# A change to a kernel

A Trainium2 kernel in Tile for eight cores. Each change is traced through the code before it is run; then its result is given, and at the end why.

## The inputs

From the reference program:

~~~python
D_MODEL = 1024
BATCH = 1
SEQ = 2048
DEPTH = 1
D_MIX = 2 * D_MODEL
D_ATT = D_MIX // 2
ATT_HEAD_DIM = 64
ATT_HEADS = D_ATT // ATT_HEAD_DIM
ATT_STEPS = 128
DILATIONS = (1, 4, 16)
D_SSM = D_MIX - D_ATT
SSM_HEAD_DIM = 64
SSM_HEADS = D_SSM // SSM_HEAD_DIM
SSM_GROUPS = 2
SSM_STATE = 128
CONV_WIDTH = 4
CHUNK = 128
D_CONV = D_SSM + 2 * SSM_GROUPS * SSM_STATE
D_IN_PROJ = 4 * D_ATT + D_SSM + D_CONV + SSM_HEADS
SPLITS = (D_ATT, 2 * D_ATT, 3 * D_ATT, 4 * D_ATT, 4 * D_ATT + D_SSM, 4 * D_ATT + D_SSM + D_CONV)
NORM_EPS = 1e-5
kernel_name = 'hybrid_dilated_attn_ssd_block'
_drawn_inputs = setup_float32
def setup_float32(seed: int = 0) -> dict:
    key = jax.random.key(0)
    ks = jax.random.split(key, 14)
    beta = (8.0 * DEPTH) ** -0.25
    f32 = jnp.float32
    x = jax.random.normal(ks[0], (BATCH, SEQ, D_MODEL), f32)
    col_scale = np.ones((D_IN_PROJ,), np.float32)
    col_scale[2 * D_ATT:3 * D_ATT] = beta
    col_scale[4 * D_ATT + D_SSM:4 * D_ATT + 2 * D_SSM] = beta
    w_in = jax.random.normal(ks[1], (DEPTH, D_MODEL, D_IN_PROJ), f32) * (D_MODEL ** -0.5) * jnp.asarray(col_scale)
    conv_w = jax.random.normal(ks[2], (DEPTH, CONV_WIDTH, D_CONV), f32) * (CONV_WIDTH ** -0.5)
    conv_b = 0.02 * jax.random.normal(ks[3], (DEPTH, D_CONV), f32)
    dt0 = jnp.exp(jax.random.uniform(ks[4], (DEPTH, SSM_HEADS), f32, math.log(1e-3), math.log(1e-1)))
    dt_bias = dt0 + jnp.log(-jnp.expm1(-dt0))
    a_log = jnp.log(jax.random.uniform(ks[5], (DEPTH, SSM_HEADS), f32, 1.0, 16.0))
    d_skip = 1.0 + 0.1 * jax.random.normal(ks[6], (DEPTH, SSM_HEADS), f32)
    att_norm_g = 1.0 + 0.1 * jax.random.normal(ks[7], (DEPTH, D_ATT), f32)
    ssm_norm_g = 1.0 + 0.1 * jax.random.normal(ks[8], (DEPTH, D_SSM), f32)
    w_out = jax.random.normal(ks[9], (DEPTH, D_MIX, D_MODEL), f32) * (D_MIX ** -0.5) * beta
    ln_g = 1.0 + 0.1 * jax.random.normal(ks[10], (DEPTH, D_MODEL), f32)
    ln_b = 0.02 * jax.random.normal(ks[11], (DEPTH, D_MODEL), f32)
    return {'x': x, 'w_in': w_in, 'conv_w': conv_w, 'conv_b': conv_b, 'dt_bias': dt_bias,
            'a_log': a_log, 'd_skip': d_skip, 'att_norm_g': att_norm_g, 'ssm_norm_g': ssm_norm_g,
            'w_out': w_out, 'ln_g': ln_g, 'ln_b': ln_b}
def setup_float32(seed=0):
    import zlib
    import numpy as np
    out = dict(_drawn_inputs(seed))
    spreads = {}
    factors = {'conv_b': 3.806, 'ln_b': 2.849, 'd_skip': 2.683}
    for name, (base, spread) in spreads.items():
        noise = np.random.default_rng([zlib.crc32(name.encode()), seed]).standard_normal(out[name].shape)
        drawn = base * np.exp(spread * noise) if base else spread * noise
        out[name] = __import__('jax').numpy.asarray(drawn.astype(out[name].dtype))
    for name, factor in factors.items():
        out[name] = (out[name] * factor).astype(out[name].dtype)
    return out
def setup_inputs():
    return {k: jnp.asarray(v).astype(jnp.bfloat16) for k, v in setup_float32(0).items()}
~~~

## The kernel

This version passes the check below. Parts that the changes do not touch are left out, as marked.

~~~python
import numpy as np
import ml_dtypes
import concourse.bass as bass
from concourse import mybir
from concourse.libnrt import ArmIdentity, get_dma_mask_from_physical
BF = mybir.dt.bfloat16
F32 = mybir.dt.float32
ACTF = mybir.ActivationFunctionType
OP = mybir.AluOpType
DIL = (1, 4, 16)
ALPHA = 2.0 ** 0.25
EPS = 1e-5
NPBF = ml_dtypes.bfloat16
GS = {1: 32, 4: 10, 16: 4}
NG = {1: 4, 4: 13, 16: 32}
G0 = {1: 13, 4: 17, 16: 30}
def input_shard_spec():
    return {}
def _split3(v):
    v = np.asarray(v, np.float32)
    hi = v.astype(NPBF).astype(np.float32)
    mid = (v - hi).astype(NPBF).astype(np.float32)
    lo = (v - hi - mid).astype(NPBF).astype(np.float32)
    return hi, mid, lo
def _tables():
    p = np.arange(128)
    ident = np.eye(128)
    tri = (p[:, None] <= p[None, :]).astype(np.float32)
    ones = np.ones((128, 128))
# ... lines 30 to 45 left out
    for H in range(2):
# ... lines 47 to 71 left out
def kernel(tc, ins, outs):
    nc = tc.nc
    x, w_in, w_out, out = ins["x"], ins["w_in"], ins["w_out"], outs[0]
# ... lines 75 to 81 left out
    pid = nc.partition_id()
    GROUPS = [list(range(8))]
    by_logical = {ArmIdentity(i, n=128).logical: ArmIdentity(i, n=128) for i in range(128)}
    from contextlib import ExitStack
    with ExitStack() as st:
        cp = st.enter_context(tc.sbuf_pool(name="cp", bufs=1))
        ps = st.enter_context(tc.psum_pool(name="ps", bufs=6))
        pj = st.enter_context(tc.psum_pool(name="pj", bufs=2))
        wk = st.enter_context(tc.sbuf_pool(name="wk", bufs=2))
        early = ExitStack()
        ep = early.enter_context(tc.sbuf_pool(name="ep", bufs=1))
        def bank(dt=F32, shape=(128, 512)):
            return ps.tile(list(shape), dt, tag="ps", name="psb")
        def pbank():
            return pj.tile([128, 512], F32, tag="pj", name="pjb")
        HS = (slice(0, 64), slice(64, 128))
        S512 = lambda c: slice(c * 512, (c + 1) * 512)
        wo = cp.tile([128, 16, 1024], BF, name="wo")
        xT = [wo[:, 4 * c:4 * c + 4, :].rearrange("p a (b f) -> p (a b) f", b=2) for c in range(4)]
        offs = {"q": pid * 128, "k": pid * 128 + 1024, "v": pid * 128 + 2048,
                "xs": pid * 128 + 5120, "za": pid * 128 + 3072, "zs": pid * 128 + 4096}
        wt = {n: ep.tile([128, 8, 128], BF, name=f"w_{n}") for n in offs}
        wbc = ep.tile([128, 8, 66], BF, name="wbc")
        def load_w(n, eng=None):
            (eng or nc.scalar).dma_start(out=wt[n][:], in_=w_in[0, :, bass.ds(offs[n], 128)].rearrange("(k p) c -> p k c", p=128))
        def load_x(c, eng=None, k0=0, k1=8):
            (eng or nc.sync).dma_start_transpose(out=xT[c][:, k0:k1, :], in_=x[0, c * 512:(c + 1) * 512, k0 * 128:k1 * 128])
        load_x(0)
        load_w("q")
        load_w("k")
        load_x(1)
        bcoff = (pid & 4) * 32 + (pid & 1) * 64 + (pid & 2) * 128
        nc.scalar.dma_start(out=wbc[:, :, 0:64], in_=w_in[0, :, bass.ds(bcoff + 6144, 64)].rearrange("(k p) c -> p k c", p=128))
        nc.scalar.dma_start(out=wbc[:, :, 64:66], in_=w_in[0, :, bass.ds(pid * 2 + 6656, 2)].rearrange("(k p) c -> p k c", p=128))
        zero = ep.tile([128, 512], BF, name="zero")
        nc.vector.memset(zero[:], 0.0)
        def warm(n, src):
            p = bank()
            for _ in range(n):
                nc.tensor.matmul(p[:], src[:, 0:128], src[:], start=True, stop=True)
        warm(25, zero)
        base = ep.tile([128, 448], F32, name="base")
        sm = cp.tile([128, 3, 2], BF, name="sm")
        for i, n in enumerate(("dt_bias", "a_log", "d_skip")):
            nc.gpsimd.dma_start(out=sm[:, i, :], in_=ins[n][0:1, bass.ds(pid * 2, 2)].to_broadcast([128, 2]))
        scol = cp.tile([128, 6], F32, name="scol")
        nc.gpsimd.dma_start(out=scol[:], in_=t_scol[bass.ds(pid, 1), :, :].rearrange("a p f -> p (a f)"))
        nc.gpsimd.dma_start(out=base[:], in_=t_base[:])
        consts = cp.tile([128, 512], BF, name="consts")
        nc.gpsimd.dma_start(out=consts[:], in_=t_const[:])
        ident, tri, gmask, ones = (consts[:, i * 128:(i + 1) * 128] for i in range(4))
        load_w("v"); load_w("xs", nc.sync)
        prm = cp.tile([32, 128], BF, name="prm")
        nc.vector.memset(prm[:], 0.0)
        prmb = ep.tile([1, 2, 128], BF, name="prmb")
        cw, cb = ins["conv_w"], ins["conv_b"]
        def load_prm():
            for i, (o, n, at) in enumerate(((pid * 128, 128, 0), (bcoff + 1024, 64, 0), (bcoff + 1024, 64, 64))):
                row = 0 if i == 0 else 4
                nc.gpsimd.dma_start(out=prm[row:row + 4, at:at + n], in_=cw[0, :, bass.ds(o, n)])
                nc.gpsimd.dma_start(out=prmb[:, row // 4, at:at + n], in_=cb[:, bass.ds(o, n)])
            nc.gpsimd.dma_start(out=prm[10:18, :], in_=ins["att_norm_g"].rearrange("o (k p) -> (o k) p", p=128))
            nc.gpsimd.dma_start(out=prm[18:26, :], in_=ins["ssm_norm_g"].rearrange("o (k p) -> (o k) p", p=128))
        augL = cp.tile([128, 5, 128], BF, name="augL")
        AUG = cp.tile([128, 2048], BF, name="AUG")
        def late_loads():
            load_x(2); load_x(3)
            load_w("za", nc.sync); load_w("zs", nc.sync)
            nc.sync.dma_start(out=augL[:], in_=t_aug[bass.ds(pid, 1), :, :].rearrange("a p (v f) -> p (a v) f", v=5))
            nc.sync.dma_start(out=AUG[0:64, :], in_=t_pat[:])
            nc.sync.dma_start(out=AUG[64:128, :], in_=t_pat[:])
        late_loads()
        MK = {0: (0, 256), 1: (256, 512), (2, 0): (512, 576), (2, 1): (576, 704)}
        masks = ep.tile([128, 2, 704], F32, name="masks")
        for di, (a, b, o) in enumerate(((0, 256, 0), (0, 256, 256), (256, 448, 512))):
            for hh in range(2):
                nc.vector.tensor_scalar(masks[:, hh, o:o + b - a], base[:, a:b], scol[:, hh * 3 + di:hh * 3 + di + 1], None, OP.mult)
        load_prm()
        Vd = [cp.tile([128, 16, 3, 64], BF, name=f"V{d}") for d in DIL]
        for t in Vd:
            nc.gpsimd.memset(t[:, :, 1:2, :], 1.0)
        prmT = cp.tile([128, 32], F32, name="prmT")
        dg = ep.tile([128, 8, 128], BF, name="dg")
        dcol = cp.tile([128, 1], F32, name="dcol")
        acol = cp.tile([128, 2], F32, name="acol")
        bl2 = cp.tile([128, 8], F32, name="bl2")
# ... lines 168 to 171 left out
        def params():
            pp = bank(BF, (128, 32))
            nc.tensor.transpose(pp[:], prm[:], ident[0:32, 0:32])
            nc.vector.tensor_copy(prmT[:], pp[:])
            for k in (4, 5, 6, 7, 0, 1, 2, 3):
                nc.vector.tensor_scalar(dg[:, k, :], ident, prmT[:, k:k + 1], None, OP.mult)
        def params2():
            nc.vector.tensor_scalar(dcol[0:64], sm[0:64, 2, 0:1], 0.5, None, OP.mult)
            nc.vector.tensor_scalar(dcol[64:128], sm[64:128, 2, 1:2], 0.5, None, OP.mult)
            nc.scalar.activation(acol[:], sm[:, 1, :], ACTF.Exp)
            nc.vector.tensor_scalar(acol[:], acol[:], -1.0, None, OP.mult)
        def proj(n, c):
            p = pbank()
            w = wt[n]
            for k in range(8):
                nc.tensor.matmul(p[:], w[:, k, :], xT[c][:, k, :], start=(k == 0), stop=(k == 7))
            return p
        qT = cp.tile([128, 2048], BF, name="qT")
        kT = cp.tile([128, 2048], BF, name="kT")
        vT = ep.tile([128, 2048], BF, name="vT")
        m = [cp.tile([128, 16, 2], BF, name=f"m{d}") for d in DIL]
        qk16 = cp.tile([128, 2, 16, 128], BF, name="qk16")
        q16, k16 = qk16[:, 0, :, :], qk16[:, 1, :, :]
        q4 = lambda t, n, r: t[:, n * 512 + r: (n + 1) * 512: 4]
        def ttr(dst, src, msk):
            jk = ep.tile([128, 256], BF, tag="junk", name="junk", bufs=2)
            n = src.shape[-1]
            nc.vector.tensor_tensor_reduce(jk[:, 0:n], src, msk, 1.0, -3e38, OP.add, OP.max, dst)
        def q_proj(c):
            p = proj("q", c)
            nc.scalar.mul(qT[:, S512(c)], p[:], 0.125)
            nc.gpsimd.tensor_copy(q16[:, :, c * 32:(c + 1) * 32], qT[:, S512(c)].rearrange("p (j r) -> p r j", r=16))
        def k_proj(c):
            p = proj("k", c)
            nc.scalar.copy(kT[:, S512(c)], p[:])
            nc.gpsimd.tensor_copy(k16[:, :, c * 32:(c + 1) * 32], kT[:, S512(c)].rearrange("p (j r) -> p r j", r=16))
        def v_proj(c):
            p = proj("v", c)
            nc.scalar.copy(vT[:, S512(c)], p[:])
        def pass1_d1(c, half):
            if True:
                S = [bank(), bank()]
# ... lines 214 to 224 left out
        def pass1_d4(c, half):
            if True:
                S = [bank(), bank()]
# ... lines 228 to 238 left out
        def pass1_d16(H, gs):
# ... lines 240 to 242 left out
            for g in gs:
                S = [bank(), bank()]
# ... lines 245 to 253 left out
        def vprep(di, n):
            p = bank(BF, (128, 4, 128))
            for i in range(4):
                if di == 0:
                    src = vT[:, (4 * n + i) * 128:(4 * n + i + 1) * 128]
                elif di == 1:
                    src = q4(vT, n, i)
                nc.tensor.transpose(p[:, i, :], src, ident[:])
            nc.scalar.copy(Vd[di][:, 4 * n:4 * n + 4, 0::2, :], p[:].rearrange("p t (h e) -> p t h e", h=2))
        def vprep16(H, g):
            p = bank(BF, (128, 4, 128))
            for i in range(4):
                r = 4 * g + i
                nc.tensor.transpose(p[64 * H:64 * H + 64, i, :], vT[:, 1024 * H + r:1024 * (H + 1):16], ident[:])
            nc.scalar.copy(Vd[2][64 * H:64 * H + 64, 4 * g:4 * g + 4, 0::2, :], p[64 * H:64 * H + 64].rearrange("p t (h e) -> p t h e", h=2))
        raw = ep.tile([128, 2051], BF, name="rawxs")
        nc.gpsimd.memset(raw[:, 0:3], 0.0)
        rbc = [ep.tile([128, 515], BF, name=f"rbc{H}") for H in range(2)]
        nc.gpsimd.memset(rbc[0][0:64, 0:3], 0.0)
        dtr = ep.tile([66, 2, 2048], BF, name="dtr")
        xsT = cp.tile([128, 2048], BF, name="xsT")
        BT = cp.tile([128, 2048], BF, name="BT")
        CT = cp.tile([128, 2048], BF, name="CT")
        bcx = [nc.dram_tensor(f"bcx{H}", [1024, 512], BF) for H in range(2)]
        zT = {n: cp.tile([128, 2048], BF, name=f"z{n}") for n in ("za", "zs")}
        def bcdt(c):
            p = pbank()
            for k in range(8):
                nc.tensor.matmul(p[0:66, :], wbc[:, k, :], xT[c][:, k, :], start=(k == 0), stop=(k == 7))
            H, lo = c // 2, 64 * (c % 2)
            nc.scalar.copy(rbc[H][lo:lo + 64, 3:515], p[0:64, :])
            if c < 3:
                n = c + 1
                nc.scalar.copy(rbc[n // 2][64 * (n % 2):64 * (n % 2) + 64, 0:3], p[0:64, 509:512])
            dr = slice(64, 66)
            nc.scalar.copy(dtr[dr, 0, S512(c)], p[dr, :])
            nc.vector.tensor_tensor(dtr[dr, 1, S512(c)], p[dr, :], dtr[dr, 0, S512(c)], OP.subtract)
        def conv(src, o, wrow, brow, dst):
            a = bank()
            for k in range(4):
                nc.tensor.matmul(a[:], dg[:, wrow + k, :], src[:, o + k:o + k + 512], start=(k == 0), stop=False)
            nc.tensor.matmul(a[:], prmb[:, brow - 8, :], ones[0:1, 0:1].to_broadcast([1, 512]), start=False, stop=True)
            t = wk.tile([128, 512], BF, tag="tanh", name="tanh")
            nc.scalar.activation(t[:], a[:], ACTF.Tanh, scale=0.5)
            nc.vector.scalar_tensor_tensor(dst, t[:], 1.0, a[:], OP.add, OP.mult)
        def exchange(H):
            sb = wk.tile([128, 512], BF, tag="sbc", name="sbc")
            conv(rbc[H], 0, 4, 9, sb[:])
            with tc.collective(replica_groups=GROUPS, shared_outs=[bcx[H][:]], sems=1) as cc:
                (recv,) = cc.sems
                cc.remote_dma_broadcast_einops(bcx[H][:], sb[:], remote_sem=recv, repeat="R p f -> S (R p) f")
                cc.wait_inc(recv, 16, acquire=[bcx[H][:]])
            for t, T in enumerate((BT, CT)):
                for i in range(2):
                    nc.gpsimd.dma_start(out=T[64 * i:64 * i + 64, H * 1024:(H + 1) * 1024].rearrange("p (t f) -> p t f", t=2),
                                      in_=bcx[H][bass.ds((pid & 4) * 128 + (2 * t + i) * 128, 128), :].rearrange("(t p) f -> p t f", t=2))
        def xs_proj(c):
            p = proj("xs", c)
            nc.scalar.copy(raw[:, 3 + c * 512:3 + (c + 1) * 512], p[:])
            conv(raw, c * 512, 0, 8, xsT[:, S512(c)])
        def gate(n, c):
            p = proj(n, c)
            t = wk.tile([128, 512], BF, tag="tanh", name="tanh")
            nc.scalar.activation(t[:], p[:], ACTF.Tanh, scale=0.5)
            nc.vector.scalar_tensor_tensor(zT[n][:, S512(c)], t[:], 1.0, p[:], OP.add, OP.mult)
        sv = {}
        cl = lambda n, d=F32: cp.tile([128, 32], d, name=n)
        c3 = lambda t: t.rearrange("p (c h) -> p c h", h=2)
        def dt_a():
            pd = bank(F32, (128, 32))
            for i in range(16):
                for j in range(2):
                    nc.tensor.matmul(pd[:, 2 * i:2 * i + 2], dtr[64:66, j, i * 128:(i + 1) * 128], ident[64:66, 64:66], start=(j == 0), stop=(j == 1))
            d0 = cl("d0")
            nc.vector.tensor_tensor(c3(d0[:]), c3(pd[:]), sm[:, 0:1, :].to_broadcast([128, 16, 2]), OP.add)
            ab = cl("ab")
            nc.scalar.activation(ab[:], d0[:], ACTF.Abs)
            nc.scalar.activation(ab[:], ab[:], ACTF.Exp, scale=-1.0)
            nc.scalar.activation(ab[:], ab[:], ACTF.Ln, bias=1.0)
            dt = cl("dt")
            nc.vector.scalar_tensor_tensor(dt[:], d0[:], 0.0, ab[:], OP.max, OP.add)
            hdt = cl("hdt")
            nc.vector.tensor_scalar(hdt[:], dt[:], 0.5, None, OP.mult)
            adt = cl("adt")
            nc.vector.tensor_tensor(c3(adt[:]), c3(dt[:]), acol[:].unsqueeze(1).to_broadcast([128, 16, 2]), OP.mult)
            ahi, alo = cl("ahi", BF), cl("alo", BF)
            nc.vector.tensor_copy(ahi[:], adt[:])
            nc.vector.tensor_tensor(alo[:], adt[:], ahi[:], OP.subtract)
            sv.update(hdt=hdt, ahi=ahi, alo=alo)
# ... lines 343 to 357 left out
        def mrep(c):
            H, jo = c // 2, (c % 2) * 32
            R = [bank() for _ in range(3)]
# ... lines 361 to 369 left out
            t = wk.tile([128, 2, 512], BF, tag="mr", name="mr")
# ... lines 371 to 376 left out
        def pt_tiles(c, v):
            i0 = 1 if (v == 1 and c == 0) else 0
            res = []
            S = [bank(), bank()]
            for hh in range(2):
# ... lines 382 to 384 left out
                else:
                    rhs = AUG[h, S512(c)].rearrange("p (j r) -> p r j", r=4)
                nc.tensor.matmul(S[hh][:, i0 * 128:], augL[h, v, :], rhs, start=True, stop=False, skip_group_check=True)
            for i in range(i0, 4):
                for hh in range(2):
                    h = HS[hh]
                    if v < 2:
                        kb = 4 * c + i - v
                        l, r = kT[h, kb * 128:(kb + 1) * 128], qT[h, (4 * c + i) * 128:(4 * c + i + 1) * 128]
                    else:
                        l, r = q4(kT, c - (v - 2), i)[h], q4(qT, c, i)[h]
                    nc.tensor.matmul(S[hh][:, i * 128:(i + 1) * 128], l, r, start=False, stop=(i == 3), skip_group_check=True)
            for hh in range(2):
                P = wk.tile([128, 4, 128], BF, tag="P", name="P", bufs=8)
                pf = P[:].rearrange("p t q -> p (t q)")
                nc.scalar.activation(pf[:, i0 * 128:], S[hh][:, i0 * 128:], ACTF.Exp)
                sgn = 1 if v % 2 == 0 else -1
                nc.gpsimd.affine_select(P[:, i0:, :], P[:, i0:, :], [[0, 4 - i0], [sgn, 128]], OP.is_ge, 0.0, base=0, channel_multiplier=-sgn)
                res.append(P)
            return res
        def pt16(H):
            nk = 64 * (H + 1)
            res = []
            for g in range(2):
                S = [bank(), bank()]
# ... lines 410 to 419 left out
                for hh in range(2):
                    P = wk.tile([128, 8, 64], BF, tag="P16", name="P16", bufs=4)
# ... lines 422 to 426 left out
        at = {}
        def att_p(c, v):
            at.setdefault(c, {})[v] = pt_tiles(c, v)
        def att_p16(H):
            at[("p16", H)] = pt16(H)
        def att_pv(c):
            H = c // 2
            nk = 64 * (H + 1)
            tiles, P16 = at[c], at[("p16", H)]
            O = [bank(), bank()]
            vsl = lambda di, t, hh: Vd[di][:, t, hh:hh + 2, :]
            for hh in range(2):
                first = True
                for i in range(4):
                    nc.tensor.matmul(O[hh][:, i * 128:(i + 1) * 128], vsl(0, 4 * c + i, hh), tiles[0][hh][:, i, :], start=first, stop=False, skip_group_check=True)
                    first = False
                for i in range(4):
                    if 4 * c + i > 0:
                        nc.tensor.matmul(O[hh][:, i * 128:(i + 1) * 128], vsl(0, 4 * c + i - 1, hh), tiles[1][hh][:, i, :], start=False, stop=False, skip_group_check=True)
                for i in range(4):
                    nc.tensor.matmul(O[hh][:, i::4], vsl(1, 4 * c + i, hh), tiles[2][hh][:, i, :], start=False, stop=False, skip_group_check=True)
                    if c > 0:
                        nc.tensor.matmul(O[hh][:, i::4], vsl(1, 4 * c - 4 + i, hh), tiles[3][hh][:, i, :], start=False, stop=False, skip_group_check=True)
                for r in range(16):
                    P = P16[(r // 8) * 2 + hh]
                    jo = (c % 2) * 32
                    nc.tensor.matmul(O[hh][:, r::16], Vd[2][0:nk, r, hh:hh + 2, :], P[0:nk, r % 8, jo:jo + 32],
                                     start=False, stop=(r == 15), skip_group_check=True)
            Lr = wk.tile([1, 2, 512], BF, tag="Lr", name="Lr", bufs=2)
            nc.scalar.copy(Lr[:, 0, :], O[0][64:65, :])
            nc.scalar.copy(Lr[:, 1, :], O[1][0:1, :])
            tiles["O"], tiles["L"] = O, Lr
        def att_l(c):
            Lr = at[c]["L"]
            pl = bank(F32, (128, 8))
            for hh in range(2):
                for i in range(4):
                    nc.tensor.matmul(pl[:, hh * 4 + i:hh * 4 + i + 1], Lr[:, hh, i * 128:(i + 1) * 128], ones[0:1, 0:1], start=True, stop=True)
            rc = wk.tile([128, 8], F32, tag="rc", name="rc")
            nc.vector.reciprocal(rc[:], pl[:])
            rcb = wk.tile([128, 8], BF, tag="rcb", name="rcb")
            nc.vector.tensor_copy(rcb[:], rc[:])
            at[c]["rcb"] = rcb
        def att_o(c):
            O, rcb = at[c]["O"], at[c]["rcb"]
            pr = bank()
            for hh in range(2):
                for i in range(4):
                    nc.tensor.matmul(pr[HS[hh], i * 128:(i + 1) * 128], rcb[:, hh * 4 + i:hh * 4 + i + 1].to_broadcast([128, 64]), ident[:], start=True, stop=True)
            gz = wk.tile([128, 512], BF, tag="gz", name="gz")
            nc.vector.tensor_tensor(gz[:], pr[:], zT["za"][:, S512(c)], OP.mult)
            for hh in range(2):
                nc.vector.tensor_tensor(attT[HS[hh], S512(c)], O[hh][HS[hh], :], gz[HS[hh], :], OP.mult)
        hst = cp.tile([128, 5, 128], F32, name="hst")
# ... lines 481 to 483 left out
        def ssd_g(g):
            pg = bank()
            for i in range(4):
                sl = slice((4 * g + i) * 128, (4 * g + i + 1) * 128)
                nc.tensor.matmul(pg[:, i * 128:(i + 1) * 128], BT[:, sl], CT[:, sl], start=True, stop=True)
            Gm = wk.tile([128, 4, 128], BF, tag="Gm", name="Gm")
            nc.vector.tensor_tensor(Gm[:], pg[:].rearrange(r4, t=4), gmask.unsqueeze(1).to_broadcast([128, 4, 128]), OP.mult)
            sd[g] = {"Gm": Gm, "M": [], "C": []}
        def ssd_m(g, hh):
# ... lines 493 to 499 left out
            E = wk.tile([128, 512], BF, tag="E", name="E")
            nc.scalar.activation(E[:], pc[:], ACTF.Exp, bias=bl2[:, 0:1])
            D = wk.tile([128, 4, 128], F32, tag="D", name="D")
            csb = s["cs"][:].rearrange("p (c h) -> p c h", h=2)[:, go // 2:go // 2 + 4, hh:hh + 1].to_broadcast([128, 4, 128])
            nc.vector.tensor_tensor(D[:], pc[:].rearrange(r4, t=4), csb, OP.min)
            Dx = wk.tile([128, 4, 128], BF, tag="Dx", name="Dx")
# ... lines 506 to 508 left out
            M = wk.tile([128, 4, 128], BF, tag="M", name="M", bufs=4)
            nc.vector.tensor_tensor(M[:], d["Gm"][:], Dx[:], OP.mult)
            Cp = wk.tile([128, 512], BF, tag="Cp", name="Cp", bufs=4)
# ... lines 512 to 514 left out
        def ssd_t(g):
# ... lines 516 to 519 left out
            xg = wk.tile([128, 8, 64], BF, tag="xg", name="xg")
            xgd = wk.tile([128, 8, 64], BF, tag="xgd", name="xgd")
# ... lines 522 to 527 left out
            Bs = wk.tile([128, 4, 128], BF, tag="Bs", name="Bs")
            nc.scalar.copy(Bs[:], pb[:])
            d.update(xg=xg, xgd=xgd, Bs=Bs)
        def ssd_s(g):
# ... lines 532 to 535 left out
            prev = wk.tile([128, 4, 128], BF, tag="prev", name="prev")
# ... lines 537 to 545 left out
        def ssd_y(g):
            d = sd[g]
            Ms, Cs, xg, prev = d["M"], d["C"], d["xg"], d["prev"]
            py = bank()
            for i in range(4):
                for hh in range(2):
                    o = py[hh * 64:hh * 64 + 64, i * 128:(i + 1) * 128]
                    nc.tensor.matmul(o, xg[:, 2 * i + hh, :], Ms[hh][:, i, :], start=(i == 0), stop=False, skip_group_check=True)
                    nc.tensor.matmul(o, prev[:, i, hh * 64:hh * 64 + 64], Cs[hh][:, i * 128:(i + 1) * 128], start=False, stop=(i == 3), skip_group_check=True)
            yv = wk.tile([128, 512], BF, tag="yv", name="yv")
            nc.vector.scalar_tensor_tensor(yv[:], xsT[:, S512(g)], dcol[:], py[:], OP.mult, OP.add)
            nc.gpsimd.tensor_tensor(ssmT[:, S512(g)], yv[:], zT["zs"][:, S512(g)], OP.mult)
        def weave(*streams):
            items = []
            for si, (lo, hi, L) in enumerate(streams):
                tot, cum = sum(c for c, _ in L), 0.0
                for n, (c, f) in enumerate(L):
                    items.append((lo + (hi - lo) * (cum + c / 2) / tot, si, n, f))
                    cum += c
            for _, _, _, f in sorted(items, key=lambda t: t[:3]):
                f()
        def th(cost, f, *a):
            return (cost, lambda: f(*a))
        def p1(c):
            return [th(0.6, pass1_d1, c, h) for h in range(2)] + [th(0.6, pass1_d4, c, h) for h in range(2)]
        def att(c):
            return [th(1.2, att_p, c, v) for v in range(4) if v < 3 or c > 0] + [th(2.5, att_pv, c), th(0.5, att_l, c), th(0.6, att_o, c)]
        def ssd(g):
            return [th(0.4, ssd_g, g), th(0.6, ssd_m, g, 0), th(0.6, ssd_m, g, 1), th(0.6, ssd_t, g), th(0.4, ssd_s, g), th(1.0, ssd_y, g)]
        def vp(c):
            return [th(0.3, vprep, 0, c), th(0.3, vprep, 1, c)]
        def d16(H):
            return [th(0.7, pass1_d16, H, (g,)) for g in range(1 + H)]
        def vp16(H):
            return [th(0.3, vprep16, H, g) for g in range(4)]
        def wo_load(i):
            nc.sync.dma_start(out=wo[:, 4 * i:4 * i + 4, :], in_=w_out[0, 512 * i:512 * (i + 1), :].rearrange("(k p) c -> p k c", p=128))
        rx = {(t, 0): cp.tile([128, 8, 128], BF, name=f"rx{t}0") for t in "as"}
        rx.update({(t, c): cp.tile([128, 8, 64], BF, name=f"rx{t}{c}") for t in "as" for c in (2, 3)})
        mix = {"a": attT, "s": ssmT}
        def a2a(parts, seg, stream=None):
            lo, n = (0, 1024) if seg == 0 else (512 * seg, 512)
            with tc.collective(replica_groups=GROUPS, shared_outs=[rx[t, seg][:] for t in parts], sems=1, stream=stream) as cc:
                tot = 0
                for t in parts:
                    tot += cc.remote_dma_broadcast_einops(rx[t, seg][:], mix[t][:, lo:lo + n].rearrange("p (s f) -> p s f", s=8),
                                                          remote_sem=cc.sems[0], rearrange="R p S f -> S p R f")
                cc.wait_inc(cc.sems[0], tot, acquire=[rx[t, seg][:] for t in parts])
                return cc.last_trigger
        P = 2.12
        q_proj(0); k_proj(0)
        pr = lambda *L: [th(P, f, *a) for f, *a in L]
        weave((0, 1, pr((bcdt, 0), (v_proj, 0), (q_proj, 1), (k_proj, 1), (bcdt, 1), (xs_proj, 0), (q_proj, 2), (k_proj, 2), (bcdt, 2),
                        (v_proj, 1), (q_proj, 3), (k_proj, 3), (bcdt, 3), (xs_proj, 1))),
              (0.0, 0.25, p1(0)), (0.36, 0.37, [th(0.1, params), th(0.1, exchange, 0), th(0.1, params2)]),
              (0.3, 0.5, p1(1)), (0.5, 0.6, d16(0)), (0.3, 0.4, vp(0)), (0.8, 0.95, vp(1) + vp16(0)), (0.65, 0.95, p1(2)))
        lpc = {}
        def late_tiles():
            early.close()
            lp = lpc["lp"] = st.enter_context(tc.sbuf_pool(name="lp", bufs=1))
            lpc["ev", 0] = lp.tile([128, 8, 1024], BF, name="ev0")
            lpc["ev", 2] = qk16[:].rearrange("p a r j -> p (a r j)").rearrange("p (r f) -> p r f", r=8)
            lpc["ev", 3] = wo[:, 8:12, :].rearrange("p a f -> p (a f)").rearrange("p (r f) -> p r f", r=8)
            lng = lpc["lng"] = lp.tile([128, 2, 1024], BF, name="lng")
            lnq = lpc["lnq"] = lp.tile([128, 2, 512], BF, name="lnq")
            xr[0] = lp.tile([128, 1024], BF, name="xr0")
            nc.sync.dma_start(out=xr[0][:], in_=x[0, bass.ds(pid * 128, 128), :])
            for i, n in enumerate(("ln_g", "ln_b")):
                nc.sync.dma_start(out=lng[:, i, :], in_=ins[n][0:1, :].to_broadcast([128, 1024]))
            for c in (2, 3):
                xr[c] = lp.tile([128, 512], BF, name=f"xr{c}")
            for h in range(2):
                for i, n in enumerate(("ln_g", "ln_b")):
                    nc.sync.dma_start(out=lnq[HS[h], i, :], in_=ins[n][0:1, S512(h)].to_broadcast([64, 512]))
                for c in (2, 3):
                    nc.sync.dma_start(out=xr[c][HS[h], :], in_=x[0, bass.ds(pid * 64 + c * 512, 64), S512(h)])
            pair = lpc["pair"] = lp.tile([128, 256], F32, name="pair")
            nc.sync.dma_start(out=pair[:], in_=t_pair[:])
        xr, vv, stats = {}, {}, {}
        def wo_scale(k):
            nc.vector.tensor_scalar(wo[:, k, :], wo[:, k, :], prmT[:, 10 + k:11 + k], None, OP.mult)
        A2 = ALPHA * ALPHA
        def rms(t, seg):
            r = rx["as"[t], seg]
            f = r.shape[-1]
            sq = wk.tile([128, 8, 128], BF, tag="sq", name="sq", bufs=1)
            nc.scalar.activation(sq[:, :, 0:f], r[:], ACTF.Square)
            pq = bank(F32, (128, 1))
            for o in range(0, 128, f):
                for k in range(8):
                    nc.tensor.matmul(pq[o:o + f, :], sq[:, k, 0:f], ones[:, 0:1], start=(k == 0), stop=(k == 7))
            sc = wk.tile([128, 1], F32, tag="sc", name="sc", bufs=4)
            nc.vector.tensor_scalar(sc[:], pq[:], A2 / 1024.0, 4 * EPS * A2, OP.mult, OP.add)
            nc.gpsimd.tensor_tensor(sc[:], sc[:], bl2[:, 1:2], OP.pow)
            rx["sc", seg, t] = sc
        def out_mm(t, n, first):
# ... lines 642 to 646 left out
            if 0 not in vv:
                vv[0] = lpc["lp"].tile([128, 1024], F32, name="v0")
                stats[0] = wk.tile([128, 2, 6], F32, tag="stats", name="stats")
# ... lines 650 to 653 left out
        def out_mmq(c, t, first):
            r = rx["as"[t], c]
            po = pbank()
            for k in range(8):
                for n in range(2):
                    nc.tensor.matmul(po[HS[n], :], r[:, k, :], wo[:, 8 * t + k, S512(n)], start=(k == 0), stop=(k == 7), skip_group_check=True)
            if c not in vv:
                vv[c] = lpc["lp"].tile([128, 512], F32, name=f"v{c}")
            v = vv[c]
            nc.vector.scalar_tensor_tensor(v[:], po[:], rx["sc", c, t][:], (xr[c] if first else v)[:], OP.mult, OP.add)
        def out_ln():
            v = vv[0]
            mv = wk.tile([128, 2], F32, tag="mv", name="mv")
            nc.vector.bn_aggr(mv[:], stats[0][:].rearrange("p a b -> p (a b)"))
            rs = wk.tile([128, 1], F32, tag="rs", name="rs")
            nc.vector.tensor_scalar(rs[:], mv[:, 1:2], EPS / A2, None, OP.add)
            nc.gpsimd.tensor_tensor(rs[:], rs[:], bl2[:, 1:2], OP.pow)
            lp, lng = lpc["lp"], lpc["lng"]
            ob = lp.tile([128, 1024], BF, name="ob0")
            nc.vector.scalar_tensor_tensor(v[:], v[:], mv[:, 0:1], lng[:, 0, :], OP.subtract, OP.mult)
            nc.vector.scalar_tensor_tensor(ob[:], v[:], rs[:], lng[:, 1, :], OP.mult, OP.add)
            ev = lpc["ev", 0]
            with tc.collective(replica_groups=GROUPS, shared_outs=[ev[:]], sems=1, stream="rows") as cc:
                cc.remote_dma_broadcast_einops(ev[:], ob[:], remote_sem=cc.sems[0], repeat="R p f -> S p R f")
                cc.wait_inc(cc.sems[0], 16, acquire=[ev[:]])
            nc.sync.dma_start(out=out[0, 0:1024, :].rearrange("(r p) c -> p r c", p=128), in_=ev[:])
        def out_lnq(c):
            v, lp, lnq, pair = vv[c], lpc["lp"], lpc["lnq"], lpc["pair"]
            stat = wk.tile([128, 6], F32, tag="statq", name="statq")
            nc.vector.bn_stats(stat[:], v[:])
            mv = wk.tile([128, 2], F32, tag="mv", name="mv")
            nc.vector.bn_aggr(mv[:], stat[:])
            pm = bank(F32, (128, 4))
            nc.tensor.matmul(pm[:, 0:2], pair[:, 0:128], mv[:], start=True, stop=True)
            nc.tensor.matmul(pm[:, 2:3], pair[:, 128:256], mv[:, 0:1], start=True, stop=True)
            mc = wk.tile([128, 3], F32, tag="mc", name="mc")
            nc.vector.tensor_tensor(mc[:], pm[:, 0:3], bl2[:, 4:7], OP.add)
            rs = wk.tile([128, 1], F32, tag="rs", name="rs")
            nc.vector.scalar_tensor_tensor(rs[:], mc[:, 2:3], mc[:, 2:3], mc[:, 1:2], OP.mult, OP.add)
            nc.gpsimd.tensor_tensor(rs[:], rs[:], bl2[:, 1:2], OP.pow)
            ob = lpc["ob", c] = lp.tile([128, 512], BF, name=f"ob{c}")
            nc.vector.scalar_tensor_tensor(v[:], v[:], mc[:, 0:1], lnq[:, 0, :], OP.subtract, OP.mult)
            nc.vector.scalar_tensor_tensor(ob[:], v[:], rs[:], lnq[:, 1, :], OP.mult, OP.add)
        def gather(cc, sem, c):
            for arm in tc.SwitchCoreId([mybir.EngineType.Pool], n=128):
                rank = arm.logical % 8
                to = by_logical[arm.logical - rank]
                cc.remote_dma(lpc["ev", c][:, rank, :], lpc["ob", c][:], remote_sem=sem, pid=to.pa.pnc, routing_id=to.pa.rid,
                              dma_engine_mask=get_dma_mask_from_physical(int(arm), int(to)))
        def gathered(cc, sem, c):
            for arm in tc.SwitchCoreId([mybir.EngineType.Pool], n=128):
                if arm.logical % 8 == 0:
                    masks_in = [get_dma_mask_from_physical(int(by_logical[arm.logical + r]), int(arm)) for r in range(8)]
                    cc.wait_inc(sem, sum(bin(mk).count("1") for mk in masks_in), acquire=[lpc["ev", c]])
        def out_write(c, after=None):
            for n in range(2):
                w = nc.sync.dma_start(out=out[0, S512(c), S512(n)].rearrange("(r p) c -> p r c", p=64), in_=lpc["ev", c][HS[n], :, :])
                if after is not None:
                    tc.add_manual_dep(w.ins, after.ins.name, mybir.DependencyInfo(mybir.DependencyClass.Sync, mybir.DependencyReason.DATA),
                                      reason="the exchange goes ahead of the store on the DMA engines")
        def out_half(t, first):
            return [th(P, out_mm, t, n, first) for n in range(2)]
        ws = lambda ks: [th(0.1, wo_scale, k) for k in ks]
        weave((0, 54, pr((gate, "za", 0), (gate, "zs", 0)) + [th(0.01, wo_load, 0)] + pr((gate, "za", 1), (gate, "zs", 1)) + [th(0.01, wo_load, 1)]
                      + pr((v_proj, 2), (xs_proj, 2), (v_proj, 3), (gate, "zs", 2), (gate, "za", 2)) + [th(0.01, wo_load, 2)]
                      + pr((xs_proj, 3), (gate, "zs", 3), (gate, "za", 3)) + [th(0.01, wo_load, 3)]),
              (0, 1, [th(0.1, exchange, 1)]), (1, 4, [th(1, dt_a), th(1, dt_b)]),
              (0, 40, [th(1.6, mrep, 0), th(1.6, mrep, 1), th(2.5, att_p16, 0)] + att(0) + att(1)),
              (8, 44, ssd(0) + ssd(1)),
              (5, 16, p1(3)), (16, 24, d16(1)),
              (25, 28, vp(2)), (34, 40, vp(3) + vp16(1)),
              (45, 46, [th(1, a2a, "s", 0, "s"), th(1, a2a, "a", 0)]),
              (36, 76, [th(1.6, mrep, 2), th(1.6, mrep, 3), th(2.5, att_p16, 1)] + att(2)), (64, 97, att(3)[:-1]),
              (44, 78, ssd(2) + ssd(3) + [th(0.1, a2a, "s", 3, "s")]),
              (77.1, 77.2, [th(0.1, a2a, "sa", 2)]),
              (40, 45, ws(range(8))), (50, 54, ws(range(8, 12))),
              (52, 54, [th(1, rms, 0, 0), th(1, rms, 1, 0)]),
              (55, 72, [th(0.01, late_tiles)] + out_half(0, True) + ws(range(12, 16)) + out_half(1, False) + [th(0.1, out_ln)]))
        rms(1, 2)
        out_mmq(2, 1, True)
        att_o(3)
        sent = a2a("a", 3)
        rms(0, 2)
        out_mmq(2, 0, False)
        rms(1, 3)
        out_mmq(3, 1, True)
        out_lnq(2)
        with tc.collective(replica_groups=GROUPS, shared_outs=[lpc["ev", 2], lpc["ev", 3]], sems=2, stream="gather", alternate_barrier_sems=True) as cc:
            gather(cc, cc.sems[0], 2)
            warm(6, consts)
            rms(0, 3)
            out_mmq(3, 0, False)
            out_lnq(3)
            gather(cc, cc.sems[1], 3)
            gathered(cc, cc.sems[0], 2)
            gathered(cc, cc.sems[1], 3)
# ... lines 750 to 752 left out
~~~

## The check

Each version is built for the chip and then run in the instruction-level simulator with its race detector on. The run must end, and the outputs must be finite and agree with the reference within bounds. A version can fail by a data race, a semaphore race, a deadlock, NaN or inf, wrong values, a read of memory that it has not written, or a refusal by the build. The simulator fills memory that was never written with NaN and refuses most reads of bytes that still belong to an earlier tile. Tile gives a tile its slot at its first write; tiles of one tag take their slots in the order in which the code first writes them, while other ready work may be reordered; a deadlock over slots is found when the kernel is built.

## Change 1, to the kernel above

~~~diff
--- before.py
+++ after.py
@@ -101,18 +101,20 @@
         offs = {"q": pid * 128, "k": pid * 128 + 1024, "v": pid * 128 + 2048,
                 "xs": pid * 128 + 5120, "za": pid * 128 + 3072, "zs": pid * 128 + 4096}
         wt = {n: ep.tile([128, 8, 128], BF, name=f"w_{n}") for n in offs}
-        wbc = ep.tile([128, 8, 66], BF, name="wbc")
+        wbc = ep.tile([128, 8, 64], BF, name="wbc")
+        wdt = ep.tile([128, 8, 32], BF, name="wdt")
         def load_w(n, eng=None):
             (eng or nc.scalar).dma_start(out=wt[n][:], in_=w_in[0, :, bass.ds(offs[n], 128)].rearrange("(k p) c -> p k c", p=128))
         def load_x(c, eng=None, k0=0, k1=8):
             (eng or nc.sync).dma_start_transpose(out=xT[c][:, k0:k1, :], in_=x[0, c * 512:(c + 1) * 512, k0 * 128:k1 * 128])
+        nc.vector.memset(wdt[:], 0.0)
         load_x(0)
         load_w("q")
         load_w("k")
         load_x(1)
         bcoff = (pid & 4) * 32 + (pid & 1) * 64 + (pid & 2) * 128
-        nc.scalar.dma_start(out=wbc[:, :, 0:64], in_=w_in[0, :, bass.ds(bcoff + 6144, 64)].rearrange("(k p) c -> p k c", p=128))
-        nc.scalar.dma_start(out=wbc[:, :, 64:66], in_=w_in[0, :, bass.ds(pid * 2 + 6656, 2)].rearrange("(k p) c -> p k c", p=128))
+        nc.scalar.dma_start(out=wbc[:], in_=w_in[0, :, bass.ds(bcoff + 6144, 64)].rearrange("(k p) c -> p k c", p=128))
+        nc.scalar.dma_start(out=wdt[:, :, 0:2], in_=w_in[0, :, bass.ds(pid * 2 + 6656, 2)].rearrange("(k p) c -> p k c", p=128))
         zero = ep.tile([128, 512], BF, name="zero")
         nc.vector.memset(zero[:], 0.0)
         def warm(n, src):
@@ -133,13 +135,14 @@
         load_w("v"); load_w("xs", nc.sync)
         prm = cp.tile([32, 128], BF, name="prm")
         nc.vector.memset(prm[:], 0.0)
-        prmb = ep.tile([1, 2, 128], BF, name="prmb")
+        prmb = ep.tile([1, 128], BF, name="prmb")
         cw, cb = ins["conv_w"], ins["conv_b"]
         def load_prm():
             for i, (o, n, at) in enumerate(((pid * 128, 128, 0), (bcoff + 1024, 64, 0), (bcoff + 1024, 64, 64))):
                 row = 0 if i == 0 else 4
                 nc.gpsimd.dma_start(out=prm[row:row + 4, at:at + n], in_=cw[0, :, bass.ds(o, n)])
-                nc.gpsimd.dma_start(out=prmb[:, row // 4, at:at + n], in_=cb[:, bass.ds(o, n)])
+                dst = prm[8:9] if i == 0 else prmb
+                nc.gpsimd.dma_start(out=dst[:, at:at + n], in_=cb[:, bass.ds(o, n)])
             nc.gpsimd.dma_start(out=prm[10:18, :], in_=ins["att_norm_g"].rearrange("o (k p) -> (o k) p", p=128))
             nc.gpsimd.dma_start(out=prm[18:26, :], in_=ins["ssm_norm_g"].rearrange("o (k p) -> (o k) p", p=128))
         augL = cp.tile([128, 5, 128], BF, name="augL")
@@ -161,7 +164,7 @@
         for t in Vd:
             nc.gpsimd.memset(t[:, :, 1:2, :], 1.0)
         prmT = cp.tile([128, 32], F32, name="prmT")
-        dg = ep.tile([128, 8, 128], BF, name="dg")
+        dg = ep.tile([128, 4, 128], BF, name="dg")
         dcol = cp.tile([128, 1], F32, name="dcol")
         acol = cp.tile([128, 2], F32, name="acol")
         bl2 = cp.tile([128, 8], F32, name="bl2")
@@ -173,8 +176,8 @@
             pp = bank(BF, (128, 32))
             nc.tensor.transpose(pp[:], prm[:], ident[0:32, 0:32])
             nc.vector.tensor_copy(prmT[:], pp[:])
-            for k in (4, 5, 6, 7, 0, 1, 2, 3):
-                nc.vector.tensor_scalar(dg[:, k, :], ident, prmT[:, k:k + 1], None, OP.mult)
+            for k in range(4):
+                nc.vector.tensor_scalar(dg[:, k, :], ident, prmT[:, 4 + k:5 + k], None, OP.mult)
         def params2():
             nc.vector.tensor_scalar(dcol[0:64], sm[0:64, 2, 0:1], 0.5, None, OP.mult)
             nc.vector.tensor_scalar(dcol[64:128], sm[64:128, 2, 1:2], 0.5, None, OP.mult)
@@ -187,7 +190,8 @@
                 nc.tensor.matmul(p[:], w[:, k, :], xT[c][:, k, :], start=(k == 0), stop=(k == 7))
             return p
         qT = cp.tile([128, 2048], BF, name="qT")
-        kT = cp.tile([128, 2048], BF, name="kT")
+        big = cp.tile([128, 4, 2048], BF, name="big")
+        kT, xsT, BT, CT = (big[:, i, :] for i in range(4))
         vT = ep.tile([128, 2048], BF, name="vT")
         m = [cp.tile([128, 16, 2], BF, name=f"m{d}") for d in DIL]
         qk16 = cp.tile([128, 2, 16, 128], BF, name="qk16")
@@ -270,29 +274,37 @@
         nc.gpsimd.memset(raw[:, 0:3], 0.0)
         rbc = [ep.tile([128, 515], BF, name=f"rbc{H}") for H in range(2)]
         nc.gpsimd.memset(rbc[0][0:64, 0:3], 0.0)
-        dtr = ep.tile([66, 2, 2048], BF, name="dtr")
-        xsT = cp.tile([128, 2048], BF, name="xsT")
-        BT = cp.tile([128, 2048], BF, name="BT")
-        CT = cp.tile([128, 2048], BF, name="CT")
+        dtr = ep.tile([128, 2, 512], BF, name="dtr")
         bcx = [nc.dram_tensor(f"bcx{H}", [1024, 512], BF) for H in range(2)]
         zT = {n: cp.tile([128, 2048], BF, name=f"z{n}") for n in ("za", "zs")}
-        def bcdt(c):
+        def bc_proj(H):
             p = pbank()
             for k in range(8):
-                nc.tensor.matmul(p[0:66, :], wbc[:, k, :], xT[c][:, k, :], start=(k == 0), stop=(k == 7))
-            H, lo = c // 2, 64 * (c % 2)
-            nc.scalar.copy(rbc[H][lo:lo + 64, 3:515], p[0:64, :])
-            if c < 3:
-                n = c + 1
-                nc.scalar.copy(rbc[n // 2][64 * (n % 2):64 * (n % 2) + 64, 0:3], p[0:64, 509:512])
-            dr = slice(64, 66)
-            nc.scalar.copy(dtr[dr, 0, S512(c)], p[dr, :])
-            nc.vector.tensor_tensor(dtr[dr, 1, S512(c)], p[dr, :], dtr[dr, 0, S512(c)], OP.subtract)
+                for i in range(2):
+                    nc.tensor.matmul(p[HS[i], :], wbc[:, k, :], xT[2 * H + i][:, k, :], start=(k == 0), stop=(k == 7), skip_group_check=True)
+            nc.scalar.copy(rbc[H][:, 3:515], p[:])
+            nc.scalar.copy(rbc[H][64:128, 0:3], p[0:64, 509:512])
+            if H == 0:
+                nc.scalar.copy(rbc[1][0:64, 0:3], p[64:128, 509:512])
+        def dt_proj():
+            p = pbank()
+            for k in range(8):
+                for c in range(4):
+                    nc.tensor.matmul(p[32 * c:32 * c + 32, :], wdt[:, k, :], xT[c][:, k, :], start=(k == 0), stop=(k == 7), skip_group_check=True)
+            nc.scalar.copy(dtr[:, 0, :], p[:])
+            nc.vector.tensor_tensor(dtr[:, 1, :], p[:], dtr[:, 0, :], OP.subtract)
         def conv(src, o, wrow, brow, dst):
-            a = bank()
-            for k in range(4):
-                nc.tensor.matmul(a[:], dg[:, wrow + k, :], src[:, o + k:o + k + 512], start=(k == 0), stop=False)
-            nc.tensor.matmul(a[:], prmb[:, brow - 8, :], ones[0:1, 0:1].to_broadcast([1, 512]), start=False, stop=True)
+            if wrow == 0:
+                wv = lambda k: prmT[:, k:k + 1]
+                a = ep.tile([128, 512], F32, tag="conv", name="conv", bufs=2)
+                nc.scalar.activation(a[:], src[:, o:o + 512], ACTF.Identity, bias=prmT[:, brow:brow + 1], scale=wv(0))
+                for k in range(1, 4):
+                    nc.vector.scalar_tensor_tensor(a[:], src[:, o + k:o + k + 512], wv(k), a[:], OP.mult, OP.add)
+            else:
+                a = bank()
+                for k in range(4):
+                    nc.tensor.matmul(a[:], dg[:, k, :], src[:, o + k:o + k + 512], start=(k == 0), stop=False)
+                nc.tensor.matmul(a[:], prmb[:], ones[0:1, 0:1].to_broadcast([1, 512]), start=False, stop=True)
             t = wk.tile([128, 512], BF, tag="tanh", name="tanh")
             nc.scalar.activation(t[:], a[:], ACTF.Tanh, scale=0.5)
             nc.vector.scalar_tensor_tensor(dst, t[:], 1.0, a[:], OP.add, OP.mult)
@@ -321,9 +333,10 @@
         c3 = lambda t: t.rearrange("p (c h) -> p c h", h=2)
         def dt_a():
             pd = bank(F32, (128, 32))
-            for i in range(16):
+            for i in range(4):
                 for j in range(2):
-                    nc.tensor.matmul(pd[:, 2 * i:2 * i + 2], dtr[64:66, j, i * 128:(i + 1) * 128], ident[64:66, 64:66], start=(j == 0), stop=(j == 1))
+                    nc.tensor.matmul(pd[:].rearrange("p (c i h) -> p i c h", c=4, i=4)[:, i], dtr[:, j, i * 128:(i + 1) * 128],
+                                     ident.rearrange("p (c f) -> p c f", f=32)[:, :, 0:2], start=(j == 0), stop=(j == 1))
             d0 = cl("d0")
             nc.vector.tensor_tensor(c3(d0[:]), c3(pd[:]), sm[:, 0:1, :].to_broadcast([128, 16, 2]), OP.add)
             ab = cl("ab")
@@ -395,7 +408,7 @@
                         l, r = q4(kT, c - (v - 2), i)[h], q4(qT, c, i)[h]
                     nc.tensor.matmul(S[hh][:, i * 128:(i + 1) * 128], l, r, start=False, stop=(i == 3), skip_group_check=True)
             for hh in range(2):
-                P = wk.tile([128, 4, 128], BF, tag="P", name="P", bufs=8)
+                P = wk.tile([128, 4, 128], BF, tag="P", name="P", bufs=12)
                 pf = P[:].rearrange("p t q -> p (t q)")
                 nc.scalar.activation(pf[:, i0 * 128:], S[hh][:, i0 * 128:], ACTF.Exp)
                 sgn = 1 if v % 2 == 0 else -1
@@ -595,15 +608,15 @@
         P = 2.12
         q_proj(0); k_proj(0)
         pr = lambda *L: [th(P, f, *a) for f, *a in L]
-        weave((0, 1, pr((bcdt, 0), (v_proj, 0), (q_proj, 1), (k_proj, 1), (bcdt, 1), (xs_proj, 0), (q_proj, 2), (k_proj, 2), (bcdt, 2),
-                        (v_proj, 1), (q_proj, 3), (k_proj, 3), (bcdt, 3), (xs_proj, 1))),
+        weave((0, 1, pr((v_proj, 0), (q_proj, 1), (k_proj, 1), (bc_proj, 0), (xs_proj, 0), (q_proj, 2), (k_proj, 2),
+                        (v_proj, 1), (q_proj, 3), (k_proj, 3), (bc_proj, 1), (dt_proj,), (xs_proj, 1))),
               (0.0, 0.25, p1(0)), (0.36, 0.37, [th(0.1, params), th(0.1, exchange, 0), th(0.1, params2)]),
               (0.3, 0.5, p1(1)), (0.5, 0.6, d16(0)), (0.3, 0.4, vp(0)), (0.8, 0.95, vp(1) + vp16(0)), (0.65, 0.95, p1(2)))
         lpc = {}
         def late_tiles():
             early.close()
             lp = lpc["lp"] = st.enter_context(tc.sbuf_pool(name="lp", bufs=1))
-            lpc["ev", 0] = lp.tile([128, 8, 1024], BF, name="ev0")
+            lpc["ev", 0] = big[:].rearrange("p a (b f) -> p (a b) f", b=2)
             lpc["ev", 2] = qk16[:].rearrange("p a r j -> p (a r j)").rearrange("p (r f) -> p r f", r=8)
             lpc["ev", 3] = wo[:, 8:12, :].rearrange("p a f -> p (a f)").rearrange("p (r f) -> p r f", r=8)
             lng = lpc["lng"] = lp.tile([128, 2, 1024], BF, name="lng")
@@ -669,14 +682,11 @@
             nc.vector.tensor_scalar(rs[:], mv[:, 1:2], EPS / A2, None, OP.add)
             nc.gpsimd.tensor_tensor(rs[:], rs[:], bl2[:, 1:2], OP.pow)
             lp, lng = lpc["lp"], lpc["lng"]
-            ob = lp.tile([128, 1024], BF, name="ob0")
-            nc.vector.scalar_tensor_tensor(v[:], v[:], mv[:, 0:1], lng[:, 0, :], OP.subtract, OP.mult)
-            nc.vector.scalar_tensor_tensor(ob[:], v[:], rs[:], lng[:, 1, :], OP.mult, OP.add)
-            ev = lpc["ev", 0]
-            with tc.collective(replica_groups=GROUPS, shared_outs=[ev[:]], sems=1, stream="rows") as cc:
-                cc.remote_dma_broadcast_einops(ev[:], ob[:], remote_sem=cc.sems[0], repeat="R p f -> S p R f")
-                cc.wait_inc(cc.sems[0], 16, acquire=[ev[:]])
-            nc.sync.dma_start(out=out[0, 0:1024, :].rearrange("(r p) c -> p r c", p=128), in_=ev[:])
+            ob = lpc["ob", 0] = lp.tile([128, 1024], BF, name="ob0")
+            for i in range(2):
+                ns = S512(i)
+                nc.vector.scalar_tensor_tensor(v[:, ns], v[:, ns], mv[:, 0:1], lng[:, 0, ns], OP.subtract, OP.mult)
+                nc.vector.scalar_tensor_tensor(ob[:, ns], v[:, ns], rs[:], lng[:, 1, ns], OP.mult, OP.add)
         def out_lnq(c):
             v, lp, lnq, pair = vv[c], lpc["lp"], lpc["lnq"], lpc["pair"]
             stat = wk.tile([128, 6], F32, tag="statq", name="statq")
@@ -707,7 +717,11 @@
                     cc.wait_inc(sem, sum(bin(mk).count("1") for mk in masks_in), acquire=[lpc["ev", c]])
         def out_write(c, after=None):
             for n in range(2):
-                w = nc.sync.dma_start(out=out[0, S512(c), S512(n)].rearrange("(r p) c -> p r c", p=64), in_=lpc["ev", c][HS[n], :, :])
+                if c == 0:
+                    o, e = out[0, 0:1024, S512(n)].rearrange("(r p) c -> p r c", p=128), lpc["ev", 0][:, :, S512(n)]
+                else:
+                    o, e = out[0, S512(c), S512(n)].rearrange("(r p) c -> p r c", p=64), lpc["ev", c][HS[n], :, :]
+                w = nc.sync.dma_start(out=o, in_=e)
                 if after is not None:
                     tc.add_manual_dep(w.ins, after.ins.name, mybir.DependencyInfo(mybir.DependencyClass.Sync, mybir.DependencyReason.DATA),
                                       reason="the exchange goes ahead of the store on the DMA engines")
@@ -723,18 +737,24 @@
               (5, 16, p1(3)), (16, 24, d16(1)),
               (25, 28, vp(2)), (34, 40, vp(3) + vp16(1)),
               (45, 46, [th(1, a2a, "s", 0, "s"), th(1, a2a, "a", 0)]),
-              (36, 76, [th(1.6, mrep, 2), th(1.6, mrep, 3), th(2.5, att_p16, 1)] + att(2)), (64, 97, att(3)[:-1]),
+              (36, 74, [th(1.6, mrep, 2), th(1.6, mrep, 3), th(2.5, att_p16, 1)] + att(2)), (64, 90, att(3)[:-3]),
               (44, 78, ssd(2) + ssd(3) + [th(0.1, a2a, "s", 3, "s")]),
               (77.1, 77.2, [th(0.1, a2a, "sa", 2)]),
               (40, 45, ws(range(8))), (50, 54, ws(range(8, 12))),
               (52, 54, [th(1, rms, 0, 0), th(1, rms, 1, 0)]),
-              (55, 72, [th(0.01, late_tiles)] + out_half(0, True) + ws(range(12, 16)) + out_half(1, False) + [th(0.1, out_ln)]))
+              (58, 88, [th(0.01, late_tiles)] + out_half(0, True) + ws(range(12, 16)) + out_half(1, False) + [th(0.1, out_ln)]))
+        att_pv(3)
         rms(1, 2)
         out_mmq(2, 1, True)
+        rms(0, 2)
+        with tc.collective(replica_groups=GROUPS, shared_outs=[lpc["ev", 0]], sems=1, stream="gather", alternate_barrier_sems=True) as cc:
+            gather(cc, cc.sems[0], 0)
+            gathered(cc, cc.sems[0], 0)
+        att_l(3)
+        out_mmq(2, 0, False)
         att_o(3)
         sent = a2a("a", 3)
-        rms(0, 2)
-        out_mmq(2, 0, False)
+        out_write(0, sent)
         rms(1, 3)
         out_mmq(3, 1, True)
         out_lnq(2)
~~~

### Trace

1. Hunks in order.
 - `wbc` becomes [128,8,64]; a new `wdt` [128,8,32] gets a DVE memset, then a DMA into columns 0:2.
 - `prmb` becomes [1,128]; the xs bias goes to `prm[8:9]`.
 - `dg` keeps only the BC taps (4); `params` builds them from `prmT[:, 4+k]`.
 - `kT, xsT, BT, CT` become slices of `big`.
 - `bcdt` splits into `bc_proj(H)` and `dt_proj()`; `dtr` becomes [128,2,512].
 - `conv` with `wrow == 0` moves to ACT and DVE, with a "conv" tag in `ep`.
 - `dt_a` does four strided passes.
 - Tag "P" goes from 8 to 12 slots.
 - The first weave's main stream goes from 14 to 13 items.
 - `ev0` aliases `big`; `out_ln` loses its broadcast and store; `out_write` gains `c == 0`.
 - The second weave's ranges and the tail order change, and a gather of segment 0 is added.

2. `wdt`: do the 30 unused columns hold data? `nc.vector.memset(wdt[:], 0.0)` is written before the DMA into `wdt[:, :, 0:2]`. Tile orders the overlapping writes, so columns 2 to 31 are zero.

3. `dt_proj`: for each k, c = 0..3 writes `p[32 * c:32 * c + 32, :]`, and all four groups are open in one bank. Could one start wipe another group? The Trainium skill's PSUM page states that first_mm clears the bank only on the 32-partition quadrants written, and that groups in different quadrants of one bank are independent. Here c = 0 owns partitions 0-31 and c = 3 owns 96-127, so no group clears another. `bc_proj` uses 0-63 and 64-127, which is two quadrants each, likewise disjoint.

4. `bc_proj` history columns. H=0: `rbc[0][:, 3:515]` takes chunks 0 and 1; `rbc[0][64:128, 0:3]` takes the tail of chunk 0; `rbc[1][0:64, 0:3]` takes `p[64:128, 509:512]`, the tail of chunk 1. H=1: `rbc[1][64:128, 0:3]` takes the tail of chunk 2. `rbc[0][0:64, 0:3]` comes from the gpsimd memset. Every column has a writer with the right chunk.

5. `dt_a`: for i=0 the output view "p (c i h) -> p i c h" gives columns 8c+2i+h = 0,1,8,9,16,17,24,25; for i=3 it gives 6,7,14,15,22,23,30,31. Column (4c+i)*2+h is the old layout. The right operand has a one at row 32c+h, which selects the dt row h of chunk c; other rows contribute zero. Each i starts at j=0 and stops at j=1 before the next start clears bits, and cleared bits leave the data. Values agree with the old form.

6. `prmb` and row 8: `dst = prm[8:9] if i == 0 else prmb`. i=0 fills row 8 with 128 values; i=1 and i=2 fill `prmb` columns 0:64 and 64:128. After the transpose, `prmT[:, 8:9]` is the xs bias and `prmT[:, 0:4]` the xs taps. `dg[:, k]` for BC uses rows 4 to 7. Indices match.

7. New dependence of the xs convolution. `conv` with `wrow == 0` reads `bias=prmT[:, brow:brow + 1], scale=wv(0)`, then `wv(1)` to `wv(3)`, all from `prmT`. The only printed writer is `nc.vector.tensor_copy(prmT[:], pp[:])` in `params`. Is `params` issued before the first `xs_proj`? The order comes from `weave`, which sorts by `lo + (hi - lo) * (cum + c / 2) / tot`.

8. First weave, new main stream: v0, q1, k1, bc0, xs0, q2, k2, v1, q3, k3, bc1, dt, xs1, which makes 13 items of cost 2.12 over (0, 1). Positions are (n+0.5)/13: v0 0.038, bc0 0.269, xs0 (n=4) 0.346, q2 0.423, xs1 0.962. The parameter stream is over (0.36, 0.37) with three items of 0.1: `params` 0.3617, `exchange` 0.365, `params2` 0.3683. So `xs_proj(0)` at 0.346 is called before `params` at 0.3617.

9. Was that so before? The old list had 14 items with xs0 at n=5, giving 5.5/14 = 0.393, later than `params`; old bcdt(1) at 0.321 preceded `exchange`. Removing one item ahead of xs0 moved it across the parameter stream. Does anything earlier call `params`? Before the weave stand only `q_proj(0); k_proj(0)` and the setup. Of the left-out lines, 168 to 171 lie between the allocation of `bl2` and `params`; nothing printed shows `prmT` filled there, and the tile is declared without a fill.

10. Consequence: the Identity activation of chunk 0 takes `prmT[:, 8:9]` and `prmT[:, 0:1]` when the program has made no write to `prmT`. Tile derives edges from program order, so there is no earlier write to wait on; the later copy in `params` is instead a write after this read. The tile has not even a slot, since the slot comes at the first write. No schedule can give these reads the transposed weights. `raw` itself is fine: its columns 0:3 and 3:515 are written before `conv`.

11. Remaining: `exchange(0)` at 0.365 follows `params` and bc0, so `dg` and `rbc[0]` are ready.

12. Tag "P": att_p(3,0) sits at 64+26/8 = 67.25 and att_pv(2) at 36+38*11.75/14.1 = 67.7, so 8+2 = 10 tiles can be live against 12 slots. No slot cycle arises.

13. Space: `ep` changes by -32+512-256-1024-6144+4096 = -2848 bytes, `wk` by +4096, a net +1248 while `ep` is live. The full sum cannot be formed, because lines that define `attT` and others are left out. `lp` shrinks by 16 KiB.

14. `ev0` over `big`: the last readers are att_p(3) on `kT` and ssd(3) on the other three, all called inside the second weave, before the collective with `shared_outs=[lpc["ev", 0]]`. All four slices are fully written, so a store on another core reads written bytes. The shape is 4 x 2048 = 8 x 1024, and row block `rank` matches `(r p) c`. The Trainium skill does not say how `alternate_barrier_sems` behaves over two uses of the stream.

15. Tail: `rms(0, 2)` precedes `out_mmq(2, 0, False)`, `att_l(3)` follows `att_pv(3)`, and the P16 tiles of H=1 live until then with no later claimant.

16. Weighing: the aliasing of `big` and the second gather are open only in unseen barrier details. The read of `prmT` in `xs_proj(0)` is certain on every schedule and comes early. The forecast is a failure by a read of memory not yet written, either reported by the simulator or stopped while the unwritten tile is being resolved; NaN through the convolution is the secondary form.

Verdict before the run: it reads memory that it has not written, or goes out of bounds (chance of passing: 3 in 100).

### Result

The version read memory that it had not written, or went out of bounds.

~~~text
concourse.bass_interp.WorkerFailure: Worker process crashed during simulation: 1 (exit code 1), 2 (exit code 1), 3 (exit code 1), 4 (exit code 1), 5 (exit code 1), 6 (exit code 1), 7 (exit code 1), 8 (exit code 1)
Worker 1 raised RuntimeError: Attempt to read data for sbuf tensor prmT_205 (id: 28) accessed memory that's uninitialized
(The other workers' errors are in this exception's `raised`, and on stderr.)
~~~

## Trying a fix

Steps 8 to 10 of the trace found this: the message's `prmT_205` is the tile `prmT`, read by `xs_proj(0)` at 0.346 before `params` at 0.3617. The parameter stream has to fall after `bc_proj(0)` at 0.269, which feeds `exchange(0)`, and before 0.346.

~~~diff
--- before.py
+++ after.py
@@ -611,5 +611,5 @@
         weave((0, 1, pr((v_proj, 0), (q_proj, 1), (k_proj, 1), (bc_proj, 0), (xs_proj, 0), (q_proj, 2), (k_proj, 2),
                         (v_proj, 1), (q_proj, 3), (k_proj, 3), (bc_proj, 1), (dt_proj,), (xs_proj, 1))),
-              (0.0, 0.25, p1(0)), (0.36, 0.37, [th(0.1, params), th(0.1, exchange, 0), th(0.1, params2)]),
+              (0.0, 0.25, p1(0)), (0.30, 0.31, [th(0.1, params), th(0.1, exchange, 0), th(0.1, params2)]),
               (0.3, 0.5, p1(1)), (0.5, 0.6, d16(0)), (0.3, 0.4, vp(0)), (0.8, 0.95, vp(1) + vp16(0)), (0.65, 0.95, p1(2)))
         lpc = {}
~~~

`params` now stands at 0.3017, `exchange(0)` at 0.305 and `params2` at 0.3083, all between 0.269 and 0.346, so `prmT`, `dg` and `rbc[0]` are written before their readers. No tile or byte is added, and the exchange again precedes `xs_proj(0)`. The risk lies in what the early stop hid: the two collectives on the stream "gather" with `ev0` over `big`. Both look sound in the printed lines, so a pass is likelier. Chance of passing: 72 in 100.

The patched version passed the check.

The run confirms that `prmT` is now written before `xs_proj(0)` reads it; the patched version was not run on a chip. The patch cures the fault: it moves the parameter stream, so that Tile makes the read wait for the copy. No part of the change is given up. The try's "has to fall" was too strict: only `params` had to come before 0.346, while `exchange(0)` had only to follow `params` and 0.269; moving `xs_proj(0)` behind `q_proj(2)`, to 5.5/13 = 0.423, would also have put the copy first. Passing also answers the forecast's doubts about space and the two "gather" collectives, as far as the check reaches.

## Why change 1 failed

Rule: by the section on the check, a version fails by a read of memory that it has not written; Tile takes its dependences from program order, which here is the order in which `weave` calls the thunks.

Before the change one thing protected these lines: `xs_proj(0)` stood at 5.5/14 = 0.393, after `params`. Its `conv` needed that order too, because it read `dg`, which `params` also writes; the dependence that step 7 calls new is new only in the tile read.

The result on a chip would be wrong too (not run): by the code's order the first xs chunk would be convolved with leftover SBUF bytes.

The trace in hindsight. The forecast was right, and by the real cause. Steps 7 to 9 decided it; recounted, 0.346, 0.3617, 0.393 and 0.321 hold.

Step 10's "The tile has not even a slot" does not mean that the read has no address: the failure came in simulation, on a named sbuf tensor, so the built program had an address for `prmT`. That settles the alternative left in step 16, a stop "while the unwritten tile is being resolved"; NaN did not come first either.

Steps 5, 12 and 13 recount correctly: the columns, 67.25 against 67.7, and -2848 + 4096 = 1248 bytes.

The patched version keeps `big` under `ev0`, the extra gather and 12 slots of "P", so the check accepts these together. Step 9 rested partly on left-out lines, and the runs agree with it.

To carry over. When a change gives a function in a weighted `weave` a new operand, or alters the items, costs or ranges of a stream, recompute the positions of each affected operand's writer and first reader; the item count alone would have put `xs_proj(0)` ahead of `params` here: 5.5/14 became 4.5/13.
